# Semaphore registry of a two-layer hybrid kernel: the `Signals` class and its construction in `build`

A Trainium2 kernel in raw Bass, reviewed for correctness before it was run.

## The reference

~~~python
import math
import jax
import jax.numpy as jnp
from jax import lax
import numpy as np
D_MODEL = 1024
BATCH = 1
SEQ = 256
DEPTH = 2
N_META = 16
EPS = 1e-6
HY_WIDTH = D_MODEL
HY_ORDER = 2
HY_SHORT = 3
HY_BANDS = 16
HY_EMB = 2 * HY_BANDS + 1
HY_FILTER_HIDDEN = 64
HY_DECAY_PCT_SHORT = 0.3
HY_DECAY_PCT_LONG = 1.5
HY_DECAY_TARGET = 1e-2
HY_FILTER_OUT_SCALE = 0.02
LRU_WIDTH = D_MODEL
LRU_BLOCKS = 8
LRU_BLOCK = LRU_WIDTH // LRU_BLOCKS
LRU_CONV = 4
LRU_C = 8.0
LRU_A_MIN = 0.9
LRU_A_MAX = 0.999
RET_HEADS = 4
RET_DK = D_MODEL // RET_HEADS
RET_DV = D_MODEL // RET_HEADS
RET_WIDTH = RET_HEADS * RET_DV
RET_CHUNK = 128
ROPE_BASE = 10000.0
N_BRANCH = 3
BRANCH_WIDTH = D_MODEL
D_FF = ((8 * D_MODEL + 3 * 256 - 1) // (3 * 256)) * 256
OFF_LRU_X = HY_ORDER * HY_WIDTH + HY_WIDTH
OFF_LRU_G = OFF_LRU_X + LRU_WIDTH
OFF_Q = OFF_LRU_G + LRU_WIDTH
OFF_K = OFF_Q + RET_HEADS * RET_DK
OFF_V = OFF_K + RET_HEADS * RET_DK
OFF_G = OFF_V + RET_WIDTH
OFF_MERGE = OFF_G + RET_WIDTH
D_IN = OFF_MERGE + N_BRANCH * D_MODEL
kernel_name = "bidir_hyena_rglru_retention_hybrid"
def rmsnorm(x, g):
    xf = x.astype(jnp.float32)
    y = xf * lax.rsqrt(jnp.mean(xf * xf, axis=-1, keepdims=True) + EPS)
    return (y * g.astype(jnp.float32)).astype(x.dtype)
def depthwise_conv(x, w, b, pad_lo, pad_hi):
    c = x.shape[-1]
    y = lax.conv_general_dilated(
        x, w[:, None, :].astype(x.dtype), window_strides=(1,),
        padding=[(pad_lo, pad_hi)], dimension_numbers=('NWC', 'WIO', 'NWC'),
        feature_group_count=c)
    return y + b.astype(x.dtype)
def hyena_filters(L, w1, b1, w2, b2, w3, b3, freq, wout):
    f32 = jnp.float32
    t = jnp.arange(L, dtype=f32)
    t_norm = t / max(L - 1, 1)
    bands = jnp.linspace(1e-4, HY_BANDS - 1, HY_BANDS, dtype=f32)
    ang = (2.0 * math.pi / L) * t[:, None] * bands[None, :]
    z = jnp.concatenate([t_norm[:, None], jnp.cos(ang), jnp.sin(ang)], axis=-1)
    fr = freq.astype(f32)
    hdn = jnp.sin(fr * (z @ w1.astype(f32) + b1.astype(f32)))
    hdn = jnp.sin(fr * (hdn @ w2.astype(f32) + b2.astype(f32)))
    hdn = jnp.sin(fr * (hdn @ w3.astype(f32) + b3.astype(f32)))
    k = (hdn @ wout.astype(f32)).reshape(L, HY_ORDER, 2, HY_WIDTH)
    max_decay = math.log(HY_DECAY_TARGET) / HY_DECAY_PCT_SHORT
    min_decay = math.log(HY_DECAY_TARGET) / HY_DECAY_PCT_LONG
    deltas = jnp.abs(jnp.linspace(min_decay, max_decay, HY_WIDTH, dtype=f32))
    window = jnp.exp(-t_norm[:, None] * deltas[None, :])
    k = k * window[:, None, None, :]
    kk = jnp.concatenate([k[:, :, 0], jnp.zeros((1, HY_ORDER, HY_WIDTH), f32), k[:0:-1, :, 1]], axis=0)
    return jnp.fft.rfft(kk, axis=0)
def hyena_mixer(proj, conv_w, conv_b, kf, skip):
    L = proj.shape[1]
    uc = depthwise_conv(proj, conv_w, conv_b, HY_SHORT // 2, HY_SHORT // 2)
    x1 = uc[..., :HY_WIDTH]
    x2 = uc[..., HY_WIDTH:2 * HY_WIDTH]
    v = uc[..., 2 * HY_WIDTH:]
    z = v.astype(jnp.float32)
    skf = skip.astype(jnp.float32)
    for o, gate in enumerate((x1, x2)):
        zf = jnp.fft.rfft(z, n=2 * L, axis=1)
        conv = jnp.fft.irfft(zf * kf[None, :, o, :], n=2 * L, axis=1)[:, :L]
        z = gate.astype(jnp.float32) * (conv + z * skf[o])
    return z.astype(proj.dtype)
def linear_scan(a, b, reverse):
    def combine(left, right):
        a_l, b_l = left
        a_r, b_r = right
        return a_l * a_r, a_r * b_l + b_r
    _, h = lax.associative_scan(combine, (a, b), reverse=reverse, axis=1)
    return h
def rglru_mixer(xb, gb, conv_w, conv_b, gate_w, gate_b, lam):
    f32 = jnp.float32
    x = depthwise_conv(xb, conv_w, conv_b, LRU_CONV // 2, LRU_CONV - 1 - LRU_CONV // 2)
    B, T, _ = x.shape
    xblk = x.reshape(B, T, LRU_BLOCKS, LRU_BLOCK)
    gates = jnp.einsum('btnc,dgncm->dgbtnm', xblk, gate_w.astype(x.dtype)).reshape(2, 2, B, T, LRU_WIDTH)
    gates = jax.nn.sigmoid(gates.astype(f32) + gate_b.astype(f32)[:, :, None, None, :])
    r, i = gates[:, 0], gates[:, 1]
    log_a = -LRU_C * r * jax.nn.softplus(-lam.astype(f32))[:, None, None, :]
    a = jnp.exp(log_a)
    b = jnp.sqrt(-jnp.expm1(2.0 * log_a)) * i * x.astype(f32)[None]
    h_f = linear_scan(a[0], b[0], reverse=False)
    h_b = linear_scan(a[1], b[1], reverse=True)
    y = (h_f + h_b) * jax.nn.gelu(gb.astype(f32))
    return y.astype(xb.dtype)
def rotary(x, pos):
    half = x.shape[-1] // 2
    inv = ROPE_BASE ** (-jnp.linspace(0.0, 1.0, half, dtype=jnp.float32))
    ang = pos[:, None] * inv[None, :]
    cos = jnp.cos(ang)[None, :, None, :]
    sin = jnp.sin(ang)[None, :, None, :]
    x1, x2 = x[..., :half], x[..., half:]
    return jnp.concatenate([x1 * cos - x2 * sin, x1 * sin + x2 * cos], axis=-1)
def retention_chunks(q, k, v, log_gamma, strict):
    C = q.shape[2]
    idx = jnp.arange(C, dtype=jnp.float32)
    diff = idx[:, None] - idx[None, :]
    mask = (diff > 0) if strict else (diff >= 0)
    decay_in = jnp.where(mask[None], jnp.exp(jnp.where(mask, diff, 0.0)[None] * log_gamma[:, None, None]), 0.0)
    scores = jnp.einsum('bnchd,bnshd->bnhcs', q, k) * decay_in
    inner = jnp.einsum('bnhcs,bnshe->bnche', scores, v)
    zeta = jnp.exp((C - 1 - idx)[:, None] * log_gamma[None, :])
    kv = jnp.einsum('bnshd,sh,bnshe->nbhde', k, zeta, v)
    chunk_decay = jnp.exp(C * log_gamma)[None, :, None, None]
    def step(state, kv_n):
        return chunk_decay * state + kv_n, state
    _, prev = lax.scan(step, jnp.zeros_like(kv[0]), kv)
    xi = jnp.exp((idx + 1.0)[:, None] * log_gamma[None, :])
    cross = jnp.einsum('bnchd,ch,nbhde->bnche', q, xi, prev)
    return inner + cross
def retention_mixer(q, k, v, g):
    f32 = jnp.float32
    B, T, _ = q.shape
    pos = jnp.arange(T, dtype=f32)
    qh = rotary(q.astype(f32).reshape(B, T, RET_HEADS, RET_DK), pos)
    kh = rotary(k.astype(f32).reshape(B, T, RET_HEADS, RET_DK), pos) * (RET_DK ** -0.5)
    vh = v.astype(f32).reshape(B, T, RET_HEADS, RET_DV)
    pad = RET_CHUNK - N_META
    P = T + pad
    n_chunks = P // RET_CHUNK
    padf = lambda t: jnp.pad(t, ((0, 0), (pad, 0), (0, 0), (0, 0)))
    chunk = lambda t: t.reshape(B, n_chunks, RET_CHUNK, RET_HEADS, t.shape[-1])
    flip = lambda t: jnp.flip(t, axis=1)
    qp, kp, vp = padf(qh), padf(kh), padf(vh)
    log_gamma = jnp.log1p(-(2.0 ** (-5.0 - jnp.arange(RET_HEADS, dtype=f32))))
    y_f = retention_chunks(chunk(qp), chunk(kp), chunk(vp), log_gamma, strict=False)
    y_b = retention_chunks(chunk(flip(qp)), chunk(flip(kp)), chunk(flip(vp)), log_gamma, strict=True)
    y = y_f.reshape(B, P, RET_HEADS, RET_DV) + flip(y_b.reshape(B, P, RET_HEADS, RET_DV))
    y = y[:, pad:]
    mu = jnp.mean(y, axis=-1, keepdims=True)
    var = jnp.mean(jnp.square(y - mu), axis=-1, keepdims=True)
    yn = ((y - mu) * lax.rsqrt(var + EPS)).reshape(B, T, RET_WIDTH)
    return (jax.nn.silu(g.astype(f32)) * yn).astype(q.dtype)
def hybrid_layer(h, norm1_g, w_in, hy_conv_w, hy_conv_b, hy_kf, hy_skip,
                 lru_conv_w, lru_conv_b, lru_gate_w, lru_gate_b, lru_lambda,
                 w_branch, w_out, norm2_g, ffn_w_gu, ffn_w_down):
    B, T, _ = h.shape
    u = rmsnorm(h, norm1_g)
    p = jnp.einsum('btd,de->bte', u, w_in)
    y_hy = hyena_mixer(p[..., :OFF_LRU_X], hy_conv_w, hy_conv_b, hy_kf, hy_skip)
    y_lru = rglru_mixer(p[..., OFF_LRU_X:OFF_LRU_G], p[..., OFF_LRU_G:OFF_Q],
                        lru_conv_w, lru_conv_b, lru_gate_w, lru_gate_b, lru_lambda)
    y_ret = retention_mixer(p[..., OFF_Q:OFF_K], p[..., OFF_K:OFF_V],
                            p[..., OFF_V:OFF_G], p[..., OFF_G:OFF_MERGE])
    gates = jax.nn.sigmoid(p[..., OFF_MERGE:].astype(jnp.float32)).reshape(B, T, N_BRANCH, D_MODEL)
    merged = jnp.zeros((B, T, D_MODEL), jnp.float32)
    for bi, yb in enumerate((y_hy, y_lru, y_ret)):
        proj = jnp.einsum('btc,cd->btd', yb, w_branch[bi]).astype(jnp.float32)
        merged = merged + gates[:, :, bi] * proj
    h = h + jnp.einsum('btd,de->bte', merged.astype(h.dtype), w_out)
    v = rmsnorm(h, norm2_g)
    gu = jnp.einsum('btd,df->btf', v, ffn_w_gu)
    hid = jax.nn.silu(gu[..., :D_FF]) * gu[..., D_FF:]
    h = h + jnp.einsum('btf,fd->btd', hid, ffn_w_down)
    return h
def setup_inputs(seed: int = 0) -> dict:
    key = jax.random.key(seed)
    ks = jax.random.split(key, 32)
    f32 = jnp.float32
    H = HY_FILTER_HIDDEN
    def nrm(k, shape, scale):
        return jax.random.normal(k, shape, f32) * scale
    u = jax.random.uniform(ks[19], (DEPTH, 2, LRU_WIDTH), f32, LRU_A_MIN, LRU_A_MAX)
    s = u ** (1.0 / LRU_C)
    return {
        "x": nrm(ks[0], (BATCH, SEQ, D_MODEL), 1.0),
        "meta_tokens": nrm(ks[1], (N_META, D_MODEL), 1.0),
        "norm1_g": 1.0 + nrm(ks[2], (DEPTH, D_MODEL), 0.02),
        "w_in": nrm(ks[3], (DEPTH, D_MODEL, D_IN), D_MODEL ** -0.5),
        "hy_conv_w": nrm(ks[4], (DEPTH, HY_SHORT, (HY_ORDER + 1) * HY_WIDTH), HY_SHORT ** -0.5),
        "hy_conv_b": nrm(ks[5], (DEPTH, (HY_ORDER + 1) * HY_WIDTH), 0.02),
        "hy_f_w1": nrm(ks[6], (DEPTH, HY_EMB, H), HY_EMB ** -0.5),
        "hy_f_b1": nrm(ks[7], (DEPTH, H), 0.02),
        "hy_f_w2": nrm(ks[8], (DEPTH, H, H), H ** -0.5),
        "hy_f_b2": nrm(ks[9], (DEPTH, H), 0.02),
        "hy_f_w3": nrm(ks[10], (DEPTH, H, H), H ** -0.5),
        "hy_f_b3": nrm(ks[11], (DEPTH, H), 0.02),
        "hy_f_freq": 1.0 + nrm(ks[12], (DEPTH, H), 0.02),
        "hy_f_wout": nrm(ks[13], (DEPTH, H, HY_ORDER * 2 * HY_WIDTH), HY_FILTER_OUT_SCALE * H ** -0.5),
        "hy_skip": nrm(ks[14], (DEPTH, HY_ORDER, HY_WIDTH), 1.0),
        "lru_conv_w": nrm(ks[15], (DEPTH, LRU_CONV, LRU_WIDTH), LRU_CONV ** -0.5),
        "lru_conv_b": nrm(ks[16], (DEPTH, LRU_WIDTH), 0.02),
        "lru_gate_w": nrm(ks[17], (DEPTH, 2, 2, LRU_BLOCKS, LRU_BLOCK, LRU_BLOCK), LRU_BLOCK ** -0.5),
        "lru_gate_b": nrm(ks[18], (DEPTH, 2, 2, LRU_WIDTH), 0.02),
        "lru_lambda": jnp.log(s) - jnp.log1p(-s),
        "w_branch": nrm(ks[20], (DEPTH, N_BRANCH, BRANCH_WIDTH, D_MODEL), BRANCH_WIDTH ** -0.5),
        "w_out": nrm(ks[21], (DEPTH, D_MODEL, D_MODEL), D_MODEL ** -0.5),
        "norm2_g": 1.0 + nrm(ks[22], (DEPTH, D_MODEL), 0.02),
        "ffn_w_gu": nrm(ks[23], (DEPTH, D_MODEL, 2 * D_FF), D_MODEL ** -0.5),
        "ffn_w_down": nrm(ks[24], (DEPTH, D_FF, D_MODEL), D_FF ** -0.5),
        "final_g": 1.0 + nrm(ks[25], (D_MODEL,), 0.02),
    }
def reference(x, meta_tokens, norm1_g, w_in, hy_conv_w, hy_conv_b, hy_f_w1, hy_f_b1,
              hy_f_w2, hy_f_b2, hy_f_w3, hy_f_b3, hy_f_freq, hy_f_wout, hy_skip,
              lru_conv_w, lru_conv_b, lru_gate_w, lru_gate_b, lru_lambda,
              w_branch, w_out, norm2_g, ffn_w_gu, ffn_w_down, final_g):
    B = x.shape[0]
    meta = jnp.broadcast_to(meta_tokens[None].astype(x.dtype), (B, N_META, D_MODEL))
    h = jnp.concatenate([meta, x], axis=1)
    T = h.shape[1]
    for l in range(DEPTH):
        hy_kf = hyena_filters(T, hy_f_w1[l], hy_f_b1[l], hy_f_w2[l], hy_f_b2[l],
                              hy_f_w3[l], hy_f_b3[l], hy_f_freq[l], hy_f_wout[l])
        h = hybrid_layer(h, norm1_g[l], w_in[l], hy_conv_w[l], hy_conv_b[l], hy_kf, hy_skip[l],
                         lru_conv_w[l], lru_conv_b[l], lru_gate_w[l], lru_gate_b[l], lru_lambda[l],
                         w_branch[l], w_out[l], norm2_g[l], ffn_w_gu[l], ffn_w_down[l])
    out = rmsnorm(h, final_g)
    return out[:, N_META:]
_drawn_inputs = setup_inputs
def setup_inputs(seed=0):
    import zlib
    import numpy as np
    out = dict(_drawn_inputs(seed))
    spreads = {}
    factors = {'hy_f_b1': 8.0,
     'hy_f_b2': 8.0,
     'hy_f_b3': 8.0,
     'hy_f_freq': 8.0,
     'lru_gate_b': 8.0,
     'norm2_g': 2.911,
     'final_g': 2.81}
    for name, (base, spread) in spreads.items():
        noise = np.random.default_rng([zlib.crc32(name.encode()), seed]).standard_normal(out[name].shape)
        drawn = base * np.exp(spread * noise) if base else spread * noise
        out[name] = jnp.asarray(drawn.astype(out[name].dtype))
    for name, factor in factors.items():
        out[name] = (out[name] * factor).astype(out[name].dtype)
    return out
~~~

## The kernel before

This version passed the check below.

Parts that the change does not touch are left out, as marked.

~~~python
from contextlib import ExitStack
import numpy as np
import concourse.bass as bass
from concourse import mybir
P = 128
DEPTH = 2
D_MODEL = 1024
SEQ = 256
N_META = 16
T = SEQ + N_META
EPS = 1e-6
KC = D_MODEL // P
HEADS = 4
D_FF = 2816
FT = D_FF // P
HID = 64
EMB = 33
BANDS = 16
CHUNKS = [(0, 96), (96, 96), (192, 80)]
CM = 96
NF = 512
HALF = 4
RAW = 3
SPL = 3
BANKS = 7
SG = 6
F32 = mybir.dt.float32
F32R = mybir.dt.float32r
ALU = mybir.AluOpType
ACT = mybir.ActivationFunctionType
C_N1, C_N2 = 0, 8
C_HW, C_HB = 16, 88
C_SKIP = 112
C_LW, C_LB = 128, 160
C_GB = 168
C_LAM = 200
N_PAR = 216
C_W1, C_W2, C_W3 = 0, 64, 128
C_B1, C_B2, C_B3, C_FR, C_SGN = 256, 257, 258, 259, 260
N_FIL = 261
# ... lines 41 to 128 left out
class Plan:
    def __init__(self):
        self.items = schedule()
        self.slabs, self.first_slab = [], {}
        self.bank, self.nth = {}, {}
        self.jobs = []
        self.before = {}
        self.order = {}
        used, owner, at = [0] * BANKS, [None] * BANKS, 0
        slab_job, self.pairs = [], 0
        for it in self.items:
            self.first_slab[it] = len(self.slabs) - (not item_jobs(it) and len(self.slabs) > 0)
            self.order.setdefault(it[0], []).append(it)
            mine = item_slabs(it)
            self.slabs += mine
            for job, n in item_jobs(it):
                if at + n > BANKS:
                    at = 0
                self.bank[job] = at
                self.before[job] = [owner[b] for b in range(at, at + n) if owner[b] is not None]
                for b in range(at, at + n):
                    owner[b] = job
                used[at + n - 1] += 1
                self.nth[job] = (at + n - 1, used[at + n - 1])
                self.jobs.append(job)
                if job[0] != it[0] or job != it:
                    self.order.setdefault(("job", job[0]), []).append(job)
                at = (at + n) % BANKS
            if it[0] == "G":
                g = [j for j, _ in item_jobs(it)]
                slab_job += [g[7], g[15]]
            elif len(mine) == 2:
                self.pairs = self.pairs + 1
                slab_job += [self.pairs, it]
            elif mine:
                slab_job += [it]
        self.first_down = len(self.slabs)
        self.slabs += [("down", n) for n in range(FT)]
        self.slab_job = slab_job
    def place(self, it):
        return self.order[it[0]].index(it) + 1
    def jplace(self, job):
        return self.order[("job", job[0])].index(job) + 1
PLAN = Plan()
N_SLAB = len(PLAN.slabs)
U = KC * T * 4
class Signals:
    def __init__(self, sem, names):
        self.__dict__.update({name: sem(name) for name in names.split()})
def build(nc, h0, slabs, params, filt, wout, fin_g, cfwd, cinv, rope, decay, window, zfeat, ident_in, out):
    plan = PLAN
    sems = []
    with ExitStack() as ctx:
        def sem(name):
            s = ctx.enter_context(nc.semaphore(name))
            sems.append(s)
            return s
        top = [(nc.sbuf_base + 31) // 32 * 32]
        def at(name, shape, offset, dt=F32):
            size = 4 * int(np.prod(shape[1:]))
            assert offset + size <= nc.sbuf_usable_end, (name, offset, size)
            return nc.alloc_sbuf_tensor_at(name, shape, dt, offset=offset)
        def sb(name, shape, dt=F32):
            t = at(name, shape, top[0], dt)
            top[0] += (4 * int(np.prod(shape[1:])) + 31) // 32 * 32
            return t
        h = sb("h", [P, KC, T])
        uh = sb("uh", [P, KC, T], F32R)
        ul = sb("ul", [P, KC, T], F32R)
        raw = sb("raw", [P, RAW, KC * P])
        wh = sb("wh", [P, SPL, KC * P], F32R)
        wl = sb("wl", [P, SPL, KC * P], F32R)
        fwd_h = sb("fwd_h", [CM, 3, 2, T], F32R)
        fwd_l = sb("fwd_l", [CM, 3, 2, T], F32R)
        inv_h = sb("inv_h", [CM, 3, 2, T], F32R)
        inv_l = sb("inv_l", [CM, 3, 2, T], F32R)
        cs = sb("cs", [P, 2, T])
        ones = sb("ones", [P, P])
        ident = sb("ident", [P, P])
        zf = sb("zf", [EMB, T])
        par = sb("par", [P, N_PAR])
        fil = sb("fil", [P, N_FIL])
        c8 = sb("c8", [P, 2, 2 * KC])
        lsp = sb("lsp", [P, 5, 2 * KC])
        hdn_s = sb("hdn_s", [P, T])
        hdn_d = sb("hdn_d", [P, T])
        rstd = sb("rstd", [P, T])
        ms = sb("ms", [P, T])
        finp = sb("finp", [P, KC])
        U0 = top[0]
        utmp = at("utmp", [P, KC, T], U0)
        tmp_b = at("tmp_b", [CM, 4, NF], U0)
        A0 = U0 + U
        oA, oB, oC, oD, oG, oX, oL, oE = (A0 + x for x in (0, U, 2 * U, 3 * U, 3 * U + 12288, 3 * U + 24576,
# ... lines 223 to 228 left out
        zt_l = at("zt_l", [CM, 3, NF], oD + 6144, F32R)
        kf = at("kf", [CM, 3, 2, NF], oG)
        sp_h = at("sp_h", [CM, 3, 2, NF], oE, F32R)
        sp_l = at("sp_l", [CM, 3, 2, NF], oE + 12288, F32R)
        tmp_a = at("tmp_a", [CM, 4, NF], oT)
        win = at("win", [CM, 3, NF], oL)
        wo_t = at("wo_t", [P, NF], oL + 6144)
        marg = at("marg", [P, 3, T], oT)
        mact = at("mact", [P, 2, T], oT + 3264)
        bh = at("bh", [P, KC, T], oA, F32R)
        bl = at("bl", [P, KC, T], oB, F32R)
        xc = at("xc", [P, KC, T], oX)
        gl = at("gl", [P, KC, T], oL)
        lh = at("lh", [P, KC, T], oE, F32R)
        ll = at("ll", [P, KC, T], oE + U, F32R)
        lth = at("lth", [P, 2, HALF, T], oC)
        lr = at("lr", [P, 2, HALF, T], oD)
        li = at("li", [P, 2, HALF, T], oG)
        la2 = at("la2", [P, 2, HALF, T], U0)
        merged = at("merged", [P, KC, T], oT)
        sg = at("sg", [P, SG, T], oE + 2 * U)
        dec = at("dec", [CM, 3, HEADS, T], oC)
        o = oC + 3 * HEADS * T * 4
        qk_h = at("qk_h", [P, 2, 2, T], o, F32R)
        qk_l = at("qk_l", [P, 2, 2, T], o + 4352, F32R)
        rv = at("rv", [P, 2, T], o + 8704)
        vt_h = at("vt_h", [CM, 3, 256], o + 10880, F32R)
        vt_l = at("vt_l", [CM, 3, 256], o + 13952, F32R)
        rot = [[at(f"rot_{x}{y}", [P, 2, T], base + 2176 * "cs".index(y)) for y in "cs"]
               for x, base in (("q", o + 17024), ("k", U0))]
        sc = at("sc", [CM, 2, T], o + 21376)
        sc_h = at("sc_h", [CM, 3, T], o + 23552, F32R)
        sc_l = at("sc_l", [CM, 3, T], o + 26816, F32R)
        ry = at("ry", [P, 2, T], o + 30080)
        rsq = at("rsq", [P, 2, T], o + 32256)
        gs = at("gs", [P, 2, T], o + 34432)
        hh = at("hh", [P, FT, T], oA, F32R)
        hl = at("hl", [P, FT, T], oA + FT * T * 4, F32R)
        craw = at("craw", [CM, 2, 3, 2, T], oA)
        ps = ctx.enter_context(nc.psum_tensor("ps", [P, BANKS + 1, 512], F32))
        full = [sem(f"bank_full{b}") for b in range(BANKS)]
        raw_in = [sem(f"raw_in{r}") for r in range(RAW)]
        slab_hi, slab_lo, down_slab = sem("slab_hi"), sem("slab_lo"), sem("down_slab")
        win_in, dec_in = sem("win_in"), sem("dec_in")
        dve_step, act_step = sem("dve_step"), sem("act_step")
        S = Signals(sem, ("mlp_read mlp_arg mlp_sin hdn sd_win sd_hi sd_lo kf_done zt_hi zt_lo z_prod pq pq_hi pq_lo "
                     "inv_read z_done b_hi b_lo sq_done ms_sum ms_rec rstd_done u_f32 u_hi u_lo hy_tap hy_done "
                     "lx_tap lx_done lg_done lx_hi lx_lo gate_done lru_tanh lru_ab lru_ix lru_th lru_sq lru_b lru_scan lru_sum lru_y l_hi l_lo "
                     "mg_done mp_done rv_done rope_ab rope_f rope_hi rope_lo rg_done vt_hi vt_lo sc_read sc_hi "
                     "sc_lo y_done mean_done rsq_done var_rec rstd_r yb_done m_hi m_lo wo_done fg_done hid_f32 "
                     "hid_hi hid_lo dn_done lam_exp c8_done pair_slab raw_next par_next win_next"))
        def made(job):
            b, n = plan.nth[job]
            return full[b], n
        def freed(job):
            k = job[0]
            jp = plan.jplace if ("job", k) in plan.order else None
            if k == "M":
                return S.mlp_read, job[1] + 1
            if k in ("Fs", "FK", "T", "I", "G", "RT", "RS"):
                return {"Fs": S.sd_win, "FK": S.kf_done, "T": S.zt_lo, "I": S.inv_read, "G": S.gate_done,
                        "RT": S.vt_lo, "RS": S.sc_read}[k], jp(job)
            if k == "W":
                return S.z_prod, (jp(job) + 1) // 2
            if k in ("rq", "rk"):
                return S.rope_ab, rope_place(job)
            return {"hy": S.hy_done, "lx": S.lx_done, "lg": S.lg_done, "mg": S.mg_done, "mp": S.mp_done,
                    "rv": S.rv_done, "rg": S.rg_done, "RP": S.y_done, "RM": S.mean_done, "RV": S.var_rec,
                    "wo": S.wo_done, "fg": S.fg_done, "fu": S.hid_f32, "dn": S.dn_done}[k], plan.place(job)
        def rope_place(it):
            return [i for i in plan.items if i[0] in ("rq", "rk")].index(it) + 1
        def slab_used(n):
            if n < plan.first_down:
                job = plan.slab_job[n]
                return (S.pair_slab, job) if isinstance(job, int) else made(job)
            m = n - plan.first_down + 1
            if (8 * m) % FT == 0:
                return made(("dn", 8 * m // FT - 1))
            return down_slab, m - m // 11
        def hy_dst(j):
            return (x1, x2, z)[j // KC][:, j % KC]
        def bank(job, m=P, n=T):
            return ps[0:m, plan.bank[job], 0:n]
        def pair(job):
            b = plan.bank[job]
            return ps[:, b:b + 2, 0:T]
        assert N_SLAB % RAW == 0
        def load_params(eng, layer):
            return eng.dma_start(par[:], params[bass.ds(layer, 1)].rearrange("a p n -> p (a n)"))
        def load_fil(eng, layer):
            return eng.dma_start(fil[:], filt[bass.ds(layer, 1)].rearrange("a p n -> p (a n)"))
        def load_window(eng, f):
            return eng.dma_start(win[:], window[:, :, f * NF:(f + 1) * NF])
        def load_wout(eng, k):
            return eng.dma_start(wo_t[:], wout[bass.ds(k, 1)].rearrange("a p n -> p (a n)"))
        c_in, c_hi, c_one = sem("c_in"), sem("c_hi"), sem("c_one")
# ... lines 325 to 371 left out
        def layer_body(layer, block):
            @block.sync
            def _(sp):
# ... lines 375 to 377 left out
                for n in range(RAW, N_SLAB):
                    sp.wait_ge(slab_lo, n - RAW + 1)
                    load(n).then_inc(raw_in[n % RAW], 16)
                    if n == plan.first_slab[("fg", 8)]:
                        sp.wait_ge(S.u_f32, 2 * KC)
                        load_params(sp, layer + 1).then_inc(S.par_next, 16)
                        load_fil(sp, layer + 1).then_inc(S.par_next, 16)
                for n in range(N_SLAB, N_SLAB + RAW):
                    sp.wait_ge(slab_lo, n - RAW + 1)
                    load(n).then_inc(S.raw_next, 16)
                sp.wait_ge(S.raw_next, 16 * RAW)
                sp.wait_ge(S.par_next, 32)
            @block.gpsimd
            def _(pool):
                n = 0
                for it in plan.items:
                    if it[0] == "W":
                        for c, (_, cn) in enumerate(CHUNKS):
                            n += 1
                            t = (tmp_a, tmp_b)[c % 2]
                            pool.wait_ge(S.z_prod, n)
                            nc.gpsimd.tensor_tensor(t[0:cn, 0], t[0:cn, 0], t[0:cn, 1], ALU.subtract).then_inc(S.pq, 1)
                            nc.gpsimd.tensor_tensor(t[0:cn, 2], t[0:cn, 2], t[0:cn, 3], ALU.add).then_inc(S.pq, 1)
                    if it[0] == "La":
                        f = it[1]
                        pool.wait_ge(S.gate_done, 16 * (f + 1))
                        for d in range(2):
                            nc.gpsimd.tensor_tensor(li[:, d], li[:, d], xc[:, 4 * f:4 * f + 4], ALU.mult).then_inc(S.lru_ix, 1)
                    if it[0] in ("rq", "rk"):
                        a, b = rot["qk".index(it[0][1])]
                        pool.wait_ge(S.rope_ab, rope_place(it))
                        nc.gpsimd.tensor_tensor(a[:, 0], a[:, 0], b[:, 1], ALU.subtract).then_inc(S.rope_f, 1)
                        nc.gpsimd.tensor_tensor(a[:, 1], a[:, 1], b[:, 0], ALU.add).then_inc(S.rope_f, 1)
            @block.scalar
            def _(act):
# ... lines 413 to 429 left out
                def load_filter(k):
                    act.wait_ge(S.sd_win, 6 * k)
                    act.wait_ge(*made(("Fs", (k - 1) // 2, (k - 1) % 2, 2, 1)))
                    load_window(act, k % 2).then_inc(win_in, 16)
# ... lines 434 to 439 left out
                for it in plan.items:
                    k = it[0]
                    split_to(plan.first_slab[it] + SPL)
                    if k == "M":
                        i = it[1]
                        act.wait_ge(S.mlp_arg, i + 1)
                        d = (mact[0:HID, 0], mact[0:HID, 1], hdn_s[:])[i]
                        nc.scalar.activation(d, marg[0:HID, 0] if i < 2 else marg[:, 0], ACT.Sin).then_inc(S.mlp_sin, 1)
                    if k == "Fs":
                        for n in range(6):
                            cc, x = n // 2, n % 2
                            cn = CHUNKS[cc][1]
                            m = nth("sd")
                            act.wait_ge(S.sd_win, m)
                            rnd(sp_h[0:cn, cc, x], tmp_a[0:cn, n % 4]).then_inc(S.sd_hi, 1)
                    if k == "FK":
                        for n in range(6):
# ... lines 457 to 460 left out
                            if n == 0 and c.get("W"):
                                act.wait_ge(S.z_prod, 3 * c["W"])
                            nc.scalar.copy(kf[0:cn, cc, x], bank(job, cn, NF)).then_inc(S.kf_done, 1)
                    if k == "FK" and it[1:] != (1, 1):
                        load_filter(2 * it[1] + it[2] + 1)
                    if k == "c8":
                        lam = par[:, C_LAM:C_LAM + 2 * KC]
                        link(nc.scalar.activation(lsp[:, 0], lam, ACT.Abs))
                        nc.scalar.activation(lsp[:, 1], lsp[:, 0], ACT.Exp, scale=-1.0).then_inc(S.lam_exp, 1)
                    if it == ("fg", 4):
                        load_window(act, 0).then_inc(S.win_next, 16)
                        load_wout(act, (layer + 1) * 4).then_inc(S.win_next, 16)
                    if it == ("nf", 1):
                        act.wait_ge(S.win_next, 32)
                    if it == ("mp", 1, 0):
                        act.wait_ge(S.l_lo, 2)
                        act.dma_start(dec[:], decay).then_inc(dec_in, 16)
                    if k == "T":
                        for cc, (_, cn) in enumerate(CHUNKS):
                            job = (*it, cc)
                            act.wait_ge(*made(job))
                            rnd(zt_h[0:cn, cc], bank(job, cn, NF)).then_inc(S.zt_hi, 1)
                    if k == "W":
                        nth("W")
                        for cc, (_, cn) in enumerate(CHUNKS):
                            t = (tmp_a, tmp_b)[cc % 2]
                            for x in range(2):
                                act.wait_ge(S.pq, nth("pq"))
                                rnd(sp_h[0:cn, cc, x], t[0:cn, 2 * x]).then_inc(S.pq_hi, 1)
                    if k == "I" and it[1] == 1:
                        for i in range(HALF):
                            j = HALF * it[2] + i
                            act.wait_ge(S.z_done, 8 + j + 1)
                            rnd(bh[:, j], z[:, j]).then_inc(S.b_hi, 1)
                    if k == "nq":
                        n, j = it[1:]
                        act.wait_ge((S.wo_done, S.dn_done)[n], j + 1)
                        nc.scalar.activation(utmp[:, j], h[:, j], ACT.Square).then_inc(S.sq_done, 1)
                    if k == "nf":
                        act.wait_ge(S.ms_rec, it[1] + 1)
                        nc.scalar.activation(rstd[:], ms[:], ACT.Sqrt).then_inc(S.rstd_done, 1)
                    if k == "u":
                        for j in range(KC):
                            act.wait_ge(S.u_f32, nth("u"))
                            rnd(uh[:, j], utmp[:, j]).then_inc(S.u_hi, 1)
                    if k == "hy":
                        j = it[1]
                        act.wait_ge(*made(it))
                        nc.scalar.activation(hy_dst(j), bank(it), ACT.Identity,
                                                 bias=par[:, C_HB + j:C_HB + j + 1],
                                                 scale=par[:, C_HW + 24 + j:C_HW + 25 + j]).then_inc(S.hy_tap, 1)
                    if k == "lx":
                        j = it[1]
                        act.wait_ge(*made(it))
                        nc.scalar.activation(xc[:, j], bank(it), ACT.Identity,
                                                 bias=par[:, C_LB + j:C_LB + j + 1],
                                                 scale=par[:, C_LW + 16 + j:C_LW + 17 + j]).then_inc(S.lx_tap, 1)
                    if k == "lg":
                        act.wait_ge(*made(it))
                        if it[1] == 0:
                            act.wait_ge(S.sd_win, 24)
                            act.wait_ge(*made(("Fs", 1, 1, 2, 1)))
                        nc.scalar.activation(gl[:, it[1]], bank(it), ACT.Gelu_apprx_tanh).then_inc(S.lg_done, 1)
                    if k == "LX":
                        f = it[1]
                        if f == 0:
                            act.wait_ge(S.lx_done, KC)
                            act.wait_ge(*made(("I", 1, 1, HALF - 1)))
                        rnd(lh[:, 4 * f:4 * f + 4], xc[:, 4 * f:4 * f + 4]).then_inc(S.lx_hi, 1)
                    if k == "G":
                        f = it[1]
                        if f == 1:
                            act.wait_ge(S.lru_scan, 2)
                        else:
                            act.wait_ge(S.b_lo, KC)
                        for n in range(HALF):
                            for d in range(2):
                                for g in range(2):
# ... lines 539 to 541 left out
                                    nc.scalar.activation((lr, li)[g][:, d, n], bank(job), ACT.Sigmoid,
                                                             bias=par[:, col:col + 1]).then_inc(S.gate_done, 1)
                                if n % 2 == 1 and d == 1:
                                    split_to(plan.first_slab[it] + n // 2 + 1 + SPL)
                    if k in ("La", "Lb"):
                        f = it[1]
                        if k == "La":
                            act.wait_ge(S.gate_done, 16 * (f + 1))
                            act.wait_ge(S.c8_done, 2)
                        else:
                            act.wait_ge(S.lru_tanh, 8 * (f + 1))
                        for d in range(2):
                            for n in range(HALF):
                                col = d * KC + HALF * f + n
                                if k == "La":
                                    nc.scalar.activation(lth[:, d, n], lr[:, d, n], ACT.Tanh,
                                                             scale=c8[:, 0, col:col + 1]).then_inc(S.lru_tanh, 1)
                                else:
                                    nc.scalar.activation(lr[:, d, n], lr[:, d, n], ACT.Exp,
                                                             scale=c8[:, 1, col:col + 1]).then_inc(S.lru_ab, 1)
                    if k == "Ld":
                        act.wait_ge(S.lru_th, it[1] + 1)
                        nc.scalar.activation(lth[:], lth[:], ACT.Sqrt).then_inc(S.lru_sq, 1)
                    if k == "Lg":
                        f = it[1]
                        act.wait_ge(S.lru_y, f + 1)
                        rnd(lh[:, 4 * f:4 * f + 4], lth[:, 0]).then_inc(S.l_hi, 1)
                    if k == "mg":
                        s = (plan.place(it) - 1) % SG
# ... lines 571 to 573 left out
                        if plan.place(it) > SG:
                            act.wait_ge(S.mp_done, plan.place(it) - SG)
                        nc.scalar.activation(sg[:, s], bank(it), ACT.Sigmoid).then_inc(S.mg_done, 1)
                    if k == "rv":
                        split_to(plan.first_slab[it] + 1 + SPL)
                        act.wait_ge(*made(it))
                        if it[1] == 0:
                            act.wait_ge(S.l_lo, 2)
                        nc.scalar.copy(rv[:], pair(it)).then_inc(S.rv_done, 1)
                    if k in ("rq", "rk"):
                        split_to(plan.first_slab[it] + 1 + SPL)
                    if k in ("qlo", "klo"):
                        x = "qk".index(k[0])
                        act.wait_ge(S.rope_f, 2 * (2 * it[1] + x + 1))
                        if it[1]:
                            act.wait_ge(*made(("RS", it[1] - 1, 2)))
                        rnd(qk_h[:, x], rot[x][0][:]).then_inc(S.rope_hi, 1)
                    if k == "rg":
                        split_to(plan.first_slab[it] + 1 + SPL)
                        act.wait_ge(*made(it))
                        if it[1]:
                            act.wait_ge(S.yb_done, it[1])
                        nc.scalar.activation(gs[:], pair(it), ACT.Silu).then_inc(S.rg_done, 1)
                    if k == "RT":
                        for cc, (_, cn) in enumerate(CHUNKS):
                            act.wait_ge(*made((*it, cc)))
                            rnd(vt_h[0:cn, cc], bank((*it, cc), cn, 256)).then_inc(S.vt_hi, 1)
                    if k == "RS":
                        for cc, (_, cn) in enumerate(CHUNKS):
                            act.wait_ge(S.sc_read, nth("sc"))
                            rnd(sc_h[0:cn, cc], sc[0:cn, c["sc"] % 2]).then_inc(S.sc_hi, 1)
                    if k == "RP":
                        act.wait_ge(*made(it))
                        if it[1]:
                            act.wait_ge(S.b_lo, KC + it[1])
                        nc.scalar.copy(ry[:], pair(it)).then_inc(S.y_done, 1)
                    if k == "RM":
                        act.wait_ge(S.mean_done, it[1] + 1)
                        nc.scalar.activation(rsq[:], ry[:], ACT.Square).then_inc(S.rsq_done, 1)
                    if k == "RV":
                        act.wait_ge(S.var_rec, it[1] + 1)
                        nc.scalar.activation(rstd[:], ms[:], ACT.Sqrt).then_inc(S.rstd_r, 1)
                        act.wait_ge(S.yb_done, it[1] + 1)
                        rnd(bh[:, 2 * it[1]:2 * it[1] + 2], ry[:]).then_inc(S.b_hi, 1)
                    if k == "ms":
                        f = it[1]
                        act.wait_ge(S.mp_done, 16 + 2 * f + 2)
                        if f == 0:
                            act.wait_ge(*made(("mp", 1, 7)))
                        rnd(lh[:, 2 * f:2 * f + 2], merged[:, 2 * f:2 * f + 2]).then_inc(S.m_hi, 1)
                    if k == "fg":
                        i = it[1]
                        act.wait_ge(*made(it))
                        if i >= SG:
                            act.wait_ge(S.hid_lo, i - SG + 1)
                        nc.scalar.activation(sg[:, i % SG], bank(it), ACT.Silu).then_inc(S.fg_done, 1)
                    if k == "fu":
                        i = it[1]
                        act.wait_ge(S.hid_f32, i + 1)
                        rnd(hh[:, i], sg[:, i % SG]).then_inc(S.hid_hi, 1)
                    if k == "dn":
                        for m in range(it[1] * FT // KC, (it[1] + 1) * FT // KC):
                            split_to(plan.first_down + m + SPL)
            @block.vector
            def _(dve):
# ... lines 639 to 658 left out
                TWO_PI = 2 * np.pi
                PI_A = 6.28125
                PI_B = float(np.float32(TWO_PI - PI_A))
                PI_C = float(TWO_PI - PI_A - PI_B)
                PI_LE = 3.1415925
                MAGIC = 1.5 * 2.0 ** 23
                for it in plan.items:
                    k = it[0]
                    split_to(plan.first_slab[it] + SPL)
                    if k == "c8":
                        dve.wait_ge(S.lam_exp, 1)
                        e, s, s2, r = lsp[:, 1], lsp[:, 2], lsp[:, 3], lsp[:, 4]
                        link(nc.vector.tensor_scalar(s2, e, 2.0, None, ALU.add))
# ... lines 672 to 679 left out
                        link(nc.vector.scalar_tensor_tensor(out=s, in0=r, scalar=2.0, in1=s, op0=ALU.mult, op1=ALU.add))
                        nc.vector.tensor_scalar(c8[:, 0], s, 8.0, None, ALU.mult).then_inc(S.c8_done, 1)
                        nc.vector.tensor_scalar(c8[:, 1], s, -8.0, None, ALU.mult).then_inc(S.c8_done, 1)
                    if k == "M":
                        i = it[1]
# ... lines 685 to 688 left out
                        nc.vector.tensor_scalar(t, bank(it, m), fil[0:m, col:col + 1],
                                                    fil[0:m, C_FR:C_FR + 1], ALU.add, ALU.mult).then_inc(S.mlp_read, 1)
                        dve.wait_ge(S.mlp_read, i + 1)
                        link(nc.vector.tensor_scalar(b, t, 1 / TWO_PI, MAGIC, ALU.mult, ALU.add))
                        link(nc.vector.tensor_scalar(b, b, MAGIC, None, ALU.subtract))
                        for p_ in (PI_A, PI_B, PI_C):
                            link(nc.vector.scalar_tensor_tensor(out=t, in0=b, scalar=-p_, in1=t,
                                                                op0=ALU.mult, op1=ALU.add))
                        nc.vector.tensor_scalar(a, t, PI_LE, -PI_LE, ALU.min, ALU.max).then_inc(S.mlp_arg, 1)
                    if it == ("Fs", 0, 0):
                        dve.wait_ge(S.mlp_sin, 3)
                        link(nc.vector.memset(hdn_s[HID:P, 0:1], 0.0))
                        nc.vector.tensor_scalar(hdn_d[:], hdn_s[:], fil[:, C_SGN:C_SGN + 1], None, ALU.mult).then_inc(S.hdn, 1)
                    if k == "Fs":
                        def lo(n):
                            cc, x = n // 2, n % 2
                            cn = CHUNKS[cc][1]
                            dve.wait_ge(S.sd_hi, nth("sd_hi"))
                            rest(sp_l[0:cn, cc, x], tmp_a[0:cn, n % 4], sp_h[0:cn, cc, x]).then_inc(S.sd_lo, 1)
                        nth("F")
                        if c["F"] > 1:
                            dve.wait_ge(win_in, 32 * (c["F"] - 1))
                        if c.get("pq_hi"):
                            dve.wait_ge(S.pq_lo, c["pq_hi"])
                            dve.wait_ge(S.z_done, 4 * c["F"] - 4)
                        for n in range(6):
                            cc, x = n // 2, n % 2
# ... lines 716 to 718 left out
                            if n >= 4:
                                dve.wait_ge(S.sd_lo, 6 * c["F"] - 6 + n - 3)
                            nc.vector.tensor_tensor(tmp_a[0:cn, n % 4], bank(job, cn, NF), win[0:cn, cc], ALU.mult).then_inc(S.sd_win, 1)
                            if n:
                                lo(n - 1)
                        lo(5)
                    if k == "T":
                        for cc, (_, cn) in enumerate(CHUNKS):
                            dve.wait_ge(S.zt_hi, nth("zt"))
                            rest(zt_l[0:cn, cc], bank((*it, cc), cn, NF), zt_h[0:cn, cc]).then_inc(S.zt_lo, 1)
                    if k == "W":
                        nth("W")
                        def lo(cc):
                            cn = CHUNKS[cc][1]
                            for x in range(2):
                                dve.wait_ge(S.pq_hi, nth("pq_hi"))
                                rest(sp_l[0:cn, cc, x], (tmp_a, tmp_b)[cc % 2][0:cn, 2 * x], sp_h[0:cn, cc, x]).then_inc(S.pq_lo, 1)
                        dve.wait_ge(S.kf_done, 6 * c["W"])
                        dve.wait_ge(S.sd_lo, 6 * c["W"])
                        for cc, (_, cn) in enumerate(CHUNKS):
                            t = (tmp_a, tmp_b)[cc % 2]
# ... lines 740 to 742 left out
                            if cc == 2:
                                dve.wait_ge(S.pq_lo, 6 * c["W"] - 4)
                            for a, b, d in ((re, 0, 0), (im, 1, 1), (re, 1, 2), (im, 0, 3)):
                                ins = nc.vector.tensor_tensor(t[0:cn, d], bank(a, cn, NF), kf[0:cn, cc, b], ALU.mult)
                            ins.then_inc(S.z_prod, 1)
                            if cc:
                                lo(cc - 1)
                        lo(2)
                    if k == "I":
                        for i in range(HALF):
# ... lines 753 to 755 left out
                            if it[1] == 0:
                                dve.wait_ge(S.hy_done, plan.place(("hy", 16 + j)))
                                dve.wait_ge(S.hy_done, plan.place(("hy", j)))
                            else:
                                dve.wait_ge(S.hy_done, plan.place(("hy", KC + j)))
                            sk = C_SKIP + it[1] * KC + j
                            nc.vector.scalar_tensor_tensor(out=z[:, j], in0=z[:, j], scalar=par[:, sk:sk + 1],
                                                               in1=bank(job), op0=ALU.mult, op1=ALU.add).then_inc(S.inv_read, 1)
                            dve.wait_ge(S.inv_read, nth("inv"))
                            nc.vector.tensor_tensor(z[:, j], z[:, j], (x1, x2)[it[1]][:, j], ALU.mult).then_inc(S.z_done, 1)
                        if it[1] == 1:
                            for i in range(HALF):
                                j = HALF * it[2] + i
                                dve.wait_ge(S.b_hi, j + 1)
                                rest(bl[:, j], z[:, j], bh[:, j]).then_inc(S.b_lo, 1)
                    if k == "nf":
                        n = it[1]
                        dve.wait_ge(S.ms_sum, n + 1)
                        link(nc.vector.tensor_scalar(ms[:], ps[:, BANKS, 0:T], 1.0 / D_MODEL, EPS, ALU.mult, ALU.add))
                        nc.vector.reciprocal(ms[:], ms[:]).then_inc(S.ms_rec, 1)
                    if k == "u":
                        n = it[1]
                        if n:
                            dve.wait_ge(S.rstd_done, n)
                        for j in range(KC + 1):
                            if j < KC:
                                g = (C_N1, C_N2)[n] + j
                                nc.vector.scalar_tensor_tensor(out=utmp[:, j], in0=h[:, j], scalar=par[:, g:g + 1],
                                                                   in1=rstd[:], op0=ALU.mult, op1=ALU.mult).then_inc(S.u_f32, 1)
                            if j:
                                dve.wait_ge(S.u_hi, nth("u"))
                                rest(ul[:, j - 1], utmp[:, j - 1], uh[:, j - 1]).then_inc(S.u_lo, 1)
                    if k == "hy":
                        j = it[1]
                        y, x = hy_dst(j), bank(it)
                        dve.wait_ge(S.hy_tap, plan.place(it))
                        col = C_HW + j
                        link(nc.vector.scalar_tensor_tensor(out=y[:, 1:T], in0=x[:, 0:T - 1], scalar=par[:, col:col + 1],
                                                            in1=y[:, 1:T], op0=ALU.mult, op1=ALU.add))
                        col += 48
                        nc.vector.scalar_tensor_tensor(out=y[:, 0:T - 1], in0=x[:, 1:T], scalar=par[:, col:col + 1],
                                                           in1=y[:, 0:T - 1], op0=ALU.mult, op1=ALU.add).then_inc(S.hy_done, 1)
                    if k == "lx":
                        j = it[1]
# ... lines 800 to 1203 left out
def kernel(**inputs):
# ... lines 1205 to 1208 left out
    aps = {n: nc.dram_tensor(n, a.shape, F32, kind="ExternalInput").ap() for n, a in arrays.items()}
    out = nc.dram_tensor("out", (P, KC, SEQ), F32, kind="ExternalOutput").ap()
# ... lines 1211 to 1215 left out
~~~

## The change

The kernel keeps its cross-engine step counters on one object, `S`, so that engine programs can name them as attributes. The change has `Signals.__init__` declare each semaphore explicitly with an assignment such as `self.mlp_read = sem("mlp_read")`, in place of splitting one long string of names. The call becomes `S = Signals(sem)`. Names, allocation order and every use of the counters are meant to stay as they were.

~~~diff
--- before.py
+++ after.py
@@ -172,10 +172,86 @@
 PLAN = Plan()
 N_SLAB = len(PLAN.slabs)
 U = KC * T * 4
 class Signals:
-    def __init__(self, sem, names):
-        self.__dict__.update({name: sem(name) for name in names.split()})
+    def __init__(self, sem):
+        self.mlp_read = sem("mlp_read")
+        self.mlp_arg = sem("mlp_arg")
+        self.mlp_sin = sem("mlp_sin")
+        self.hdn = sem("hdn")
+        self.sd_win = sem("sd_win")
+        self.sd_hi = sem("sd_hi")
+        self.sd_lo = sem("sd_lo")
+        self.kf_done = sem("kf_done")
+        self.zt_hi = sem("zt_hi")
+        self.zt_lo = sem("zt_lo")
+        self.z_prod = sem("z_prod")
+        self.pq = sem("pq")
+        self.pq_hi = sem("pq_hi")
+        self.pq_lo = sem("pq_lo")
+        self.inv_read = sem("inv_read")
+        self.z_done = sem("z_done")
+        self.b_hi = sem("b_hi")
+        self.b_lo = sem("b_lo")
+        self.sq_done = sem("sq_done")
+        self.ms_sum = sem("ms_sum")
+        self.ms_rec = sem("ms_rec")
+        self.rstd_done = sem("rstd_done")
+        self.u_f32 = sem("u_f32")
+        self.u_hi = sem("u_hi")
+        self.u_lo = sem("u_lo")
+        self.hy_tap = sem("hy_tap")
+        self.hy_done = sem("hy_done")
+        self.lx_tap = sem("lx_tap")
+        self.lx_done = sem("lx_done")
+        self.lg_done = sem("lg_done")
+        self.lx_hi = sem("lx_hi")
+        self.lx_lo = sem("lx_lo")
+        self.gate_done = sem("gate_done")
+        self.lru_tanh = sem("lru_tanh")
+        self.lru_ab = sem("lru_ab")
+        self.lru_ix = sem("lru_ix")
+        self.lru_th = sem("lru_th")
+        self.lru_sq = sem("lru_sq")
+        self.lru_b = sem("lru_b")
+        self.lru_scan = sem("lru_scan")
+        self.lru_sum = sem("lru_sum")
+        self.lru_y = sem("lru_y")
+        self.l_hi = sem("l_hi")
+        self.l_lo = sem("l_lo")
+        self.mg_done = sem("mg_done")
+        self.mp_done = sem("mp_done")
+        self.rv_done = sem("rv_done")
+        self.rope_ab = sem("rope_ab")
+        self.rope_f = sem("rope_f")
+        self.rope_hi = sem("rope_hi")
+        self.rope_lo = sem("rope_lo")
+        self.rg_done = sem("rg_done")
+        self.vt_hi = sem("vt_hi")
+        self.vt_lo = sem("vt_lo")
+        self.sc_read = sem("sc_read")
+        self.sc_hi = sem("sc_hi")
+        self.sc_lo = sem("sc_lo")
+        self.y_done = sem("y_done")
+        self.mean_done = sem("mean_done")
+        self.rsq_done = sem("rsq_done")
+        self.var_rec = sem("var_rec")
+        self.rstd_r = sem("rstd_r")
+        self.yb_done = sem("yb_done")
+        self.m_hi = sem("m_hi")
+        self.m_lo = sem("m_lo")
+        self.wo_done = sem("wo_done")
+        self.fg_done = sem("fg_done")
+        self.hid_f32 = sem("hid_f32")
+        self.hid_hi = sem("hid_hi")
+        self.hid_lo = sem("hid_lo")
+        self.dn_done = sem("dn_done")
+        self.lam_exp = sem("lam_exp")
+        self.c8_done = sem("c8_done")
+        self.pair_slab = sem("pair_slab")
+        self.raw_next = sem("raw_next")
+        self.par_next = sem("par_next")
+        self.win_next = sem("win_next")
 def build(nc, h0, slabs, params, filt, wout, fin_g, cfwd, cinv, rope, decay, window, zfeat, ident_in, out):
     plan = PLAN
     sems = []
     with ExitStack() as ctx:
@@ -270,14 +346,9 @@
         raw_in = [sem(f"raw_in{r}") for r in range(RAW)]
         slab_hi, slab_lo, down_slab = sem("slab_hi"), sem("slab_lo"), sem("down_slab")
         win_in, dec_in = sem("win_in"), sem("dec_in")
         dve_step, act_step = sem("dve_step"), sem("act_step")
-        S = Signals(sem, ("mlp_read mlp_arg mlp_sin hdn sd_win sd_hi sd_lo kf_done zt_hi zt_lo z_prod pq pq_hi pq_lo "
-                     "inv_read z_done b_hi b_lo sq_done ms_sum ms_rec rstd_done u_f32 u_hi u_lo hy_tap hy_done "
-                     "lx_tap lx_done lg_done lx_hi lx_lo gate_done lru_tanh lru_ab lru_ix lru_th lru_sq lru_b lru_scan lru_sum lru_y l_hi l_lo "
-                     "mg_done mp_done rv_done rope_ab rope_f rope_hi rope_lo rg_done vt_hi vt_lo sc_read sc_hi "
-                     "sc_lo y_done mean_done rsq_done var_rec rstd_r yb_done m_hi m_lo wo_done fg_done hid_f32 "
-                     "hid_hi hid_lo dn_done lam_exp c8_done pair_slab raw_next par_next win_next"))
+        S = Signals(sem)
         def made(job):
             b, n = plan.nth[job]
             return full[b], n
         def freed(job):
~~~

## The check

The check is the build for the chip, then a run in the instruction-level simulator with its race detector on. The run must end, and the outputs must be finite and agree with the reference within bounds. The ways it can end:

A. it passes
B. a data race: two accesses to the same memory (SBUF, PSUM or DRAM) that nothing orders, a PSUM bank conflict among them
C. a semaphore race: a wait that different increments can meet, or an increment or clear that is not ordered with a wait and can change what the wait sees
D. deadlock or hang: instructions wait on each other for ever, whether the build finds the cycle, the simulator stops, or the run times out
E. NaN or inf turns up in an output or on the way
F. wrong values: finite, but they differ from the reference by more than the check allows
G. a read of memory that was never written or still holds another tile's data, or an access out of bounds
H. the build refuses the kernel: no space, an operand or instruction that the hardware rules do not allow, or a check of the builder such as low-precision accumulation
I. the chip stops the program with an error

## The review, before the run

The change touches no instruction, wait, buffer or access pattern. It can only break the kernel through the set of semaphores it creates, the names they are bound to, the order of allocation, or another caller of the constructor.

**Missing or misspelled names.** The old string has six pieces.
- `mlp_read` to `pq_lo` is 14 names.
- `inv_read` to `hy_done` is 13.
- `lx_tap` to `l_lo` is 17.
- `mg_done` to `sc_hi` is 12.
- `sc_lo` to `hid_f32` is 12.
- `hid_hi` to `win_next` is 9.

That makes 77. The new constructor has 77 assignments, and walking both lists side by side gives the same name at every position. A missing one that an engine program uses would raise an AttributeError at build. `freed`, `slab_used` and the visible engine programs use only attributes in the list.

**Two names on one semaphore, or a crossed binding.** This would be the dangerous form, because it builds and then races or hangs. Each line has the form `self.X = sem("X")`, so the look-alikes were compared letter by letter:
- `sd_hi`/`sd_lo`, `pq`/`pq_hi`/`pq_lo`, `b_hi`/`b_lo`, `u_hi`/`u_lo`
- `lx_hi`/`lx_lo` against `l_hi`/`l_lo`
- `lru_th` against `lru_tanh`, and `lru_b` against `lru_ab`
- `rstd_done` against `rstd_r`
- `m_hi`/`m_lo` against `hid_hi`/`hid_lo`

Attribute and string agree in all of them. No name is assigned twice, so no semaphore is orphaned.

**The old string's joins.** Every piece but the last ends in a space (`pq_lo `, `hy_done `, `l_lo `, `sc_hi `, `hid_f32 `). The old split therefore fused no names, and the two sets really are equal.

**Allocation and clearing.** `sem` enters `nc.semaphore(name)` on the `ExitStack` and appends to `sems`. Calls come in the same order as before, after `full`, `raw_in`, `slab_hi`, `win_in` and `dve_step`, and before `c_in`. The contents and order of `sems` are the same, so any reset between layers that walks `sems` covers the same counters. The visible total is 7 + 3 + 3 + 2 + 2 + 77 + 3 = 97, well under the 256 that the Trainium skill's overview page gives per NeuronCore.

**Attribute access.** Plain assignment fills the instance dictionary exactly as `self.__dict__.update` did, in the same insertion order. Code that walked `S.__dict__` would see the same thing.

**Counts against waits.** These are unchanged, but samples were checked.
- `pq`: Pool makes 2 increments for each of 3 chunks per `W`. Scalar waits on `nth("pq")` twice per chunk.
- `gate_done`: `G` runs 4 × 2 × 2 = 16 activations per half, matching `16 * (f + 1)`.
- `z_prod`: one increment per chunk on the last of four products. Pool's `n` advances by one per chunk, and `freed` for `W` uses `(jp + 1) // 2` for the re/im pair.
- `par_next`: two DMAs at 16 each against a wait of 32.
- `raw_next`: `RAW` DMAs at 16 against `16 * RAW`.
- `win_next`: two DMAs at 16 against 32.

**Buffers, PSUM, shapes, numerics.** SBUF offsets, `plan.bank`, the hi/lo float32r splits and the activations are untouched, so the passing version's behaviour carries over. Nothing new is read uninitialised.

**Least trusted place.** A second call of `Signals` with two arguments, hidden in the omitted lines, would now raise a TypeError at build. The only visible call is the updated one, and the neighbouring constants `c_in`, `c_hi`, `c_one` use `sem` directly. The diff also shows every changed line, so a stale call is unlikely.

Chances: A 97%, B 0.5%, C 0.5%, D 0.5%, E 0.1%, F 0.4%, G 0.1%, H 0.8%, I 0.1%.

Forecast: A.

## The result

The version passed the check.

## Why

The version before the change passed, and this version passed. The change rewrites only how 77 counters are created and named. Nothing in the diff touches an instruction, a wait or an address.

**The set of names.** The six pieces of the old string hold 14, 13, 17, 12, 12 and 9 names, 77 in all. The diff's own header agrees. `-172,10 +172,86` keeps 8 context lines, so 78 lines were added: one `def __init__(self, sem):` and 77 assignments. Read side by side, the names match in order. A misspelled left side, say `self.hid_hl` for `self.hid_hi`, would have left `S.hid_hi` undefined. The scalar program's `rnd(hh[:, i], sg[:, i % SG]).then_inc(S.hid_hi, 1)` would then have raised an error while the kernel was being built.

**One counter for each name.** Each assignment makes its own call of `sem`, and each left side occurs once. In the code shown, producer and consumer both reach a counter through the attribute. For example, `.then_inc(S.pq, 1)` on the Pool engine and `act.wait_ge(S.pq, nth("pq"))` on the scalar engine meet on the same object. A chained form such as `self.pq = self.pq_hi = sem("pq")` would have merged two counters. Waits on `pq` could then have been met by increments meant for `pq_hi`.

**Registration.** The constructor receives the local `sem`, which does `s = ctx.enter_context(nc.semaphore(name))` and `sems.append(s)`. All 77 counters therefore still land in `sems`, in the same order as before. They come after `dve_step, act_step = sem("dve_step"), sem("act_step")` and before `c_in, c_hi, c_one`. Calling `nc.semaphore` directly in the class would have skipped that list. What the list is used for lies in lines left out above, so the effect of such a slip is not settled.

**Number of semaphores.** The visible total is 7 + 3 + 3 + 2 + 2 + 77 + 3 = 97, the same as before. The Trainium skill's overview page gives 256 for each NeuronCore.

**The call.** `S = Signals(sem)` matches the new signature. Keeping the old two-argument call would have raised a TypeError. The pass shows that no such call is reached.

**Counts against waits.** These are inherited unchanged.
- `G` makes 4 × 2 × 2 = 16 increments of `gate_done` for each half, against `act.wait_ge(S.gate_done, 16 * (f + 1))`.
- Two DMAs of 16 meet `sp.wait_ge(S.par_next, 32)`.
- Two more meet `act.wait_ge(S.win_next, 32)`.

The evidence does not settle whether the two versions build byte-identical programs; that comparison is not run. Nor does it settle whether left-out code reads a semaphore by its string name.

## On a chip

No chip run is shown for either version. By the code, the change leaves instructions and waits alone, so it should add no new risk on a chip. What stays open belongs to the kernel as it stood, for example the limited accuracy of the activation tables that the Trainium skill's ScalarE page describes.

## The review in hindsight

The forecast was right. The deciding step was "The new constructor has 77 assignments, and walking both lists side by side gives the same name at every position", together with the check that order and `sems` are unchanged.

Two arguments were weaker than they read. Under "Two names on one semaphore, or a crossed binding", the review says of both forms that the slip "builds and then races or hangs". That can hold for two names on one semaphore, but the review applies it to a crossed binding too. With lines of the form `self.X = sem("X")`, every call makes a new semaphore, and the engine programs shown go through the attribute. A wrong string would therefore only mislabel a counter, unless names must be unique or are looked up somewhere, which is not shown. Real sharing would need a chained assignment or one object bound twice, and the form of the lines rules that out at sight.

On a second caller, the review says "The diff also shows every changed line, so a stale call is unlikely". A stale call would be an unchanged line, so the diff would not show it outside its context lines. Only the left-out text or the build could close that doubt, and the build did.

## What to carry to other kernels

When a list of semaphore names is turned into explicit assignments, compare the two sets by count and by order, and check that each left side occurs once and makes its own allocation. Check that creation still goes through the same helper, so that any list it keeps holds the same counters in the same order. Look for stale callers in the unchanged text, because a diff need not show them. Where a string label differs from its attribute, check whether something looks the semaphore up by that label or requires labels to be unique.
